# A change to a kernel

A Trainium2 kernel in Tile. Each change is traced through the code before it is run; then its result is given, and at the end why.

## The reference

~~~python
import numpy as np
def setup_inputs():
    batch, n_heads, seq, head_dim = (8, 8, 1024, 64)
    return {'x': np.random.randn(batch, n_heads, seq, head_dim).astype(np.float32), 'freqs': (1.0 / 10000 ** (2 * np.arange(head_dim // 2) / head_dim)).astype(np.float32), 'positions': np.arange(seq).astype(np.int32), 'scale': 0.5}
def reference(x: np.ndarray, freqs: np.ndarray, positions: np.ndarray, scale: float) -> np.ndarray:
    half = x.shape[-1] // 2
    scaled_positions = positions * scale
    angles = np.outer(scaled_positions, freqs)
    cos = np.cos(angles)
    sin = np.sin(angles)
    x_first, x_second = (x[:, :, :, :half].copy(), x[:, :, :, half:].copy())
    out_first = x_first * cos - x_second * sin
    out_second = x_first * sin + x_second * cos
    return np.concatenate([out_first, out_second], axis=-1).astype(np.float32)
import numpy as _np_drawn
_drawn = setup_inputs
def setup_inputs():
    _np_drawn.random.seed(35813958)
    return _drawn()
~~~

## The kernel

This version passes the check below.

~~~python
from contextlib import ExitStack
import numpy as np
import concourse.bass as bass
import concourse.tile as tile
from concourse import bass_utils, mybir
from concourse._compat import with_exitstack
FP32 = mybir.dt.float32
FP16 = mybir.dt.float16
I32 = mybir.dt.int32
AF = mybir.ActivationFunctionType
ALU = mybir.AluOpType
_MAGIC = 12582912.0
_TWO_PI_DN = float(np.float32(np.uint32(0x40C90FDA).view(np.float32)))
@with_exitstack
def kernel_body(
    ctx: ExitStack,
    tc: tile.TileContext,
    x: bass.AP,
    freqs: bass.AP,
    positions: bass.AP,
    scale: bass.AP,
    out: bass.AP,
):
    nc = tc.nc
    pin = tc.keep_in_program_order
    B, Hh, S, D = x.shape
    NBH = B * Hh
    half = D // 2
    P = nc.NUM_PARTITIONS
    HEADS = 16
    HP = P // HEADS
    K = S // HP
    N = K * D
    NU = NBH // HEADS
    KH = K // 2
    NH = KH * D
    K8 = S // P
    G = P // HP
    W = K8 * half
    assert S % HP == 0 and D == 2 * half and NBH % HEADS == 0 and G * K8 == K
    fscale = float(scale)
    xv = x.rearrange("b h s d -> (b h s d)").rearrange("(u p n) -> u p n", p=P, n=N)
    ov = out.rearrange("b h s d -> (b h s d)").rearrange("(u p n) -> u p n", p=P, n=N)
    consts = ctx.enter_context(tc.tile_pool(name="consts", bufs=1))
    tmp = ctx.enter_context(tc.tile_pool(name="tmp", bufs=1))
    psum = ctx.enter_context(tc.tile_pool(name="psum", bufs=1, space=bass.MemoryType.PSUM))
    spread = ctx.enter_context(tc.tile_pool(name="spread", bufs=3, space=bass.MemoryType.PSUM))
    xin = ctx.enter_context(tc.tile_pool(name="xin", bufs=1))
    xout = ctx.enter_context(tc.tile_pool(name="xout", bufs=3))
    X0f = xout.tile([P, N], FP32, tag="O")
    Q = NH // 2
    pin(nc.sync.dma_start(out=X0f[:, :Q], in_=xv[0][:, NH : NH + Q]))
    pos_i64 = consts.tile([P, K8], positions.dtype)
    pin(nc.scalar.dma_start(out=pos_i64, in_=positions.rearrange("(p k) -> p k", k=K8)))
    freq_row = consts.tile([1, half], FP32)
    pin(nc.scalar.dma_start(out=freq_row, in_=freqs[None, :]))
    pin(nc.scalar.dma_start(out=X0f[:, Q:NH], in_=xv[0][:, NH + Q :]))
    X = [xin.tile([P, K, 2, half], FP16, name=f"X{u}") for u in range(NU)]
    Xf = [t.rearrange("p k h j -> p (k h j)") for t in X]
    one = consts.tile([P, G, HP], FP16)
    sel = consts.tile([P, G, HEADS, HP], FP16)
    coef = consts.tile([1, P], FP32)
    quarter = consts.tile([P, 1], FP32)
    pin(nc.gpsimd.dma_start(out=Xf[0][:, :NH], in_=xv[0][:, :NH]))
    pin(nc.gpsimd.memset(coef, fscale / (2.0 * np.pi)))
    pin(nc.gpsimd.memset(quarter, np.pi / 2.0))
    pin(nc.gpsimd.memset(one, 0.0))
    pin(nc.gpsimd.affine_select(
        out=one, in_=one, compare_op=ALU.not_equal, fill=1.0, base=0,
        pattern=[[-1, G], [-G, HP]], channel_multiplier=1,
    ))
    for u in range(1, NU):
        pin(nc.gpsimd.dma_start(out=Xf[u], in_=xv[u]))
    pin(nc.vector.tensor_copy(out=sel, in_=one.unsqueeze(2).broadcast_to((P, G, HEADS, HP))))
    cfreq = psum.tile([P, half], FP32)
    nc.tensor.matmul(out=cfreq, lhsT=coef, rhs=freq_row, start=True, stop=True)
    posf = consts.tile([P, K8], FP32)
    pin(nc.vector.tensor_copy(
        out=posf, in_=pos_i64.bitcast(I32).rearrange("p (k t) -> p k t", t=2)[:, :, 0]
    ))
    y = tmp.tile([P, K8, half], FP32)
    pin(nc.vector.tensor_tensor(
        out=y,
        in0=posf.unsqueeze(2).broadcast_to((P, K8, half)),
        in1=cfreq.unsqueeze(1).broadcast_to((P, K8, half)),
        op=ALU.mult,
    ))
    m = tmp.tile([P, K8, half], FP32)
    pin(nc.vector.tensor_scalar(out=m, in0=y, scalar1=_MAGIC, scalar2=None, op0=ALU.add))
    r = tmp.tile([P, K8, half], FP32)
    pin(nc.vector.scalar_tensor_tensor(
        out=r, in0=m, scalar=_MAGIC, in1=y, op0=ALU.subtract, op1=ALU.subtract
    ))
    tab = consts.tile([P, 2, K8, half], FP16)
    pin(nc.scalar.activation(out=tab[:, 0], in_=r, func=AF.Sin, bias=0.0, scale=-_TWO_PI_DN))
    ra = tmp.tile([P, K8, half], FP32)
    pin(nc.vector.tensor_scalar(
        out=ra.bitcast(I32), in0=r.bitcast(I32), scalar1=0x7FFFFFFF, scalar2=None, op0=ALU.bitwise_and
    ))
    pin(nc.scalar.activation(out=tab[:, 1], in_=ra, func=AF.Sin, bias=quarter, scale=-_TWO_PI_DN))
    T = consts.tile([P, 2, K, half], FP16)
    for g in range(0, G, 2):
        ps = spread.tile([P, 2, 2, W], FP32, tag="g")
        for i in range(2):
            nc.tensor.matmul(
                out=ps[:, i].rearrange("p t w -> p (t w)"),
                lhsT=sel[:, g + i].rearrange("s h q -> s (h q)"),
                rhs=tab.rearrange("s t k j -> s (t k j)"),
                start=True, stop=True,
            )
        dst = T[:, :, g * K8 : (g + 2) * K8, :].rearrange("p t (i k) j -> p i t (k j)", i=2)
        if g in (0, 4):
            pin(nc.vector.tensor_copy(out=dst, in_=ps))
        else:
            pin(nc.scalar.copy(out=dst, in_=ps))
    pin(nc.scalar.copy(out=Xf[0][:, NH:], in_=X0f[:, :NH]))
    for u in range(NU):
        OUT = xout.tile([P, N], FP32, tag="O")
        for s in range(2):
            ks = slice(s * KH, (s + 1) * KH)
            ns = slice(s * NH, (s + 1) * NH)
            Xs = X[u][:, ks]
            sin_b = T[:, 0, ks].unsqueeze(2).broadcast_to((P, KH, 2, half))
            cos_b = T[:, 1, ks].unsqueeze(2).broadcast_to((P, KH, 2, half))
            pr = tmp.tile([P, KH, 2, half], FP16, tag="pr")
            pin(nc.vector.tensor_tensor(out=pr, in0=Xs, in1=sin_b, op=ALU.mult))
            pin(nc.vector.tensor_tensor(out=Xs, in0=Xs, in1=cos_b, op=ALU.mult))
            pin(nc.vector.tensor_tensor(
                out=Xs[:, :, 0, :], in0=Xs[:, :, 0, :], in1=pr[:, :, 1, :], op=ALU.subtract
            ))
            pin(nc.vector.tensor_tensor(
                out=Xs[:, :, 1, :], in0=pr[:, :, 0, :], in1=Xs[:, :, 1, :], op=ALU.add
            ))
            pin(nc.scalar.copy(out=OUT[:, ns], in_=Xf[u][:, ns]))
            if u in (0, NU - 1):
                pin(nc.sync.dma_start(out=ov[u][:, ns], in_=OUT[:, ns]))
        if u not in (0, NU - 1):
            pin(nc.gpsimd.dma_start(out=ov[u], in_=OUT))
_INS = ['x', 'freqs', 'positions', 'scale']
_OUTS = [((8, 8, 1024, 64), 'float32')]
_NUMBERS = {'scale': 0.5}
def kernel(**inputs):
    import numpy as _np
    import concourse.bacc as _bacc
    import concourse.tile as _tile
    from concourse import mybir as _mybir
    from concourse.bass_utils import run_bass_kernel_spmd as _run
    nc = _bacc.Bacc("TRN2", target_bir_lowering=False, num_devices=1)
    arrays, args = {}, []
    for name in _INS:
        if name in _NUMBERS:
            args.append(_NUMBERS[name])
            continue
        a = _np.ascontiguousarray(inputs[name])
        if a.dtype.kind in "iu":
            a = a.astype(_np.int64)
        arrays[f"in_{name}_dram"] = a
        args.append(nc.dram_tensor(f"in_{name}_dram", a.shape, _mybir.dt.from_np(a.dtype), kind="ExternalInput").ap())
    for i, (shape, dtype) in enumerate(_OUTS):
        dt = _mybir.dt.from_np(_np.dtype(dtype))
        args.append(nc.dram_tensor(f"out_{i}_dram", shape, dt, kind="ExternalOutput").ap())
    with _tile.TileContext(nc) as tc:
        kernel_body(tc, *args)
    r = _run(nc, [arrays], core_ids=[0])
    got = tuple(r.results[0][f"out_{i}_dram"] for i in range(len(_OUTS)))
    return got[0]
~~~

## The check

Each version is built for the chip and then run in the instruction-level simulator with its race detector on. The run must end, and the outputs must be finite and agree with the reference within bounds. A version can fail by a data race, a semaphore race, a deadlock, NaN or inf, wrong values, a read of memory that it has not written, or a refusal by the build. The simulator fills memory that was never written with NaN and refuses most reads of bytes that still belong to an earlier tile. Tile gives a tile its slot at its first write; tiles of one tag take their slots in the order in which the code first writes them, while other ready work may be reordered; a deadlock over slots is found when the kernel is built.

## Change 1, to the kernel above

~~~diff
--- before.py
+++ after.py
@@ -48,20 +48,19 @@
     xin = ctx.enter_context(tc.tile_pool(name="xin", bufs=1))
     xout = ctx.enter_context(tc.tile_pool(name="xout", bufs=3))
     X0f = xout.tile([P, N], FP32, tag="O")
-    Q = NH // 2
-    pin(nc.sync.dma_start(out=X0f[:, :Q], in_=xv[0][:, NH : NH + Q]))
+    Q = N // 4
+    pin(nc.sync.dma_start(out=X0f[:, :Q], in_=xv[0][:, N - Q :]))
     pos_i64 = consts.tile([P, K8], positions.dtype)
     pin(nc.scalar.dma_start(out=pos_i64, in_=positions.rearrange("(p k) -> p k", k=K8)))
     freq_row = consts.tile([1, half], FP32)
     pin(nc.scalar.dma_start(out=freq_row, in_=freqs[None, :]))
-    pin(nc.scalar.dma_start(out=X0f[:, Q:NH], in_=xv[0][:, NH + Q :]))
     X = [xin.tile([P, K, 2, half], FP16, name=f"X{u}") for u in range(NU)]
     Xf = [t.rearrange("p k h j -> p (k h j)") for t in X]
     one = consts.tile([P, G, HP], FP16)
     sel = consts.tile([P, G, HEADS, HP], FP16)
     coef = consts.tile([1, P], FP32)
     quarter = consts.tile([P, 1], FP32)
-    pin(nc.gpsimd.dma_start(out=Xf[0][:, :NH], in_=xv[0][:, :NH]))
+    pin(nc.gpsimd.dma_start(out=Xf[0][:, : N - Q], in_=xv[0][:, : N - Q]))
     pin(nc.gpsimd.memset(coef, fscale / (2.0 * np.pi)))
     pin(nc.gpsimd.memset(quarter, np.pi / 2.0))
     pin(nc.gpsimd.memset(one, 0.0))
@@ -113,7 +112,7 @@
             pin(nc.vector.tensor_copy(out=dst, in_=ps))
         else:
             pin(nc.scalar.copy(out=dst, in_=ps))
-    pin(nc.scalar.copy(out=Xf[0][:, NH:], in_=X0f[:, :NH]))
+    pin(nc.scalar.copy(out=Xf[0][:, N - Q :], in_=X0f[:, :Q]))
     for u in range(NU):
         OUT = xout.tile([P, N], FP32, tag="O")
         for s in range(2):
@@ -133,7 +132,8 @@
             ))
             pin(nc.scalar.copy(out=OUT[:, ns], in_=Xf[u][:, ns]))
             if u in (0, NU - 1):
-                pin(nc.sync.dma_start(out=ov[u][:, ns], in_=OUT[:, ns]))
+                eng = nc.gpsimd if (u, s) == (0, 1) else nc.sync
+                pin(eng.dma_start(out=ov[u][:, ns], in_=OUT[:, ns]))
         if u not in (0, NU - 1):
             pin(nc.gpsimd.dma_start(out=ov[u], in_=OUT))
 _INS = ['x', 'freqs', 'positions', 'scale']
~~~

### Trace

1. The hunks in order.
 - `Q = N // 4` replaces `NH // 2`, and the sync load now reads `xv[0][:, N - Q :]` into `X0f[:, :Q]` (tag "O").
 - The scalar-queue load into `X0f[:, Q:NH]` is removed.
 - The gpsimd load of `Xf[0]` widens from `:NH` to `: N - Q`.
 - The scalar copy now writes `Xf[0][:, N - Q :]` from `X0f[:, :Q]`.
 - For u=0, s=1 the store of `OUT[:, ns]` moves from `nc.sync` to `nc.gpsimd`.

2. Constants. B=8, Hh=8, S=1024, D=64, so NBH=64, half=32, P=128, HEADS=16, HP=8, K=128, N=8192, NU=4, KH=64, NH=4096. The old Q is 2048 and the new Q is 8192//4 = 2048. The sync load source is columns 6144:8192, 2048 wide, and the destination `X0f[:, :2048]` has the same width, fp32 on both sides, so no cast is asked of a HWDGE queue.

3. Does every column of `Xf[0]` get a writer, with the right data? The gpsimd load writes 0:6144 from source columns 0:6144. The copy writes 6144:8192 from X0f 0:2048, which holds source columns 6144:8192. The two ranges meet at 6144 with neither gap nor overlap, and the column mapping is the identity.

4. Does anything still read the X0f bytes whose load was removed? Columns 2048:4096 of X0f are now never written. The only reader of X0f is `in_=X0f[:, :Q]`, which stops at 2048. The old read to NH was replaced in the same diff, so no unwritten byte is read.

5. Legality of the widened load. Source fp32, destination fp16, issued by `nc.gpsimd`; the Trainium skill's DMA page allows a cast only on the SWDGE path, and this is that path. The loads for u=1..3 are 8192 wide per partition with the same cast, larger than 6144. Dim 0 is the 128 partitions and the free run is contiguous.

6. Readers of X0 in the loop. For u=0, s=0, `Xs` is k 0:64, columns 0:4096, all from the gpsimd load. For s=1 it is columns 4096:8192: 4096:6144 come from that load and 6144:8192 from the scalar copy. Might the vector multiply start with only one writer done? Both writers are recorded on the same tile through `Xf[0]`, and Tile derives the read-after-write waits for each, whatever the engine. The boundary 6144 is k=96, a whole row of 64 elements, but even a ragged edge would only change which accesses overlap.

7. The moved store. `eng` is `nc.gpsimd` only at (0,1). It reads `OUT[:, 4096:8192]` in SBUF and writes `ov[0][:, 4096:8192]`, fp32 to fp32. The writer of those bytes is `nc.scalar.copy(out=OUT[:, ns], ...)` just above, and the DMA depends on it as a traced read. The sync store for (0,0) covers columns 0:4096 of both OUT and `ov[0]`; the ranges are disjoint, so no order between the two queues is needed.

8. Slots of tag "O", bufs=3. First writes: X0f slot 0, OUT0 slot 1, OUT1 slot 2, OUT2 after X0f is released, OUT3 after OUT0 is released. X0f is released after its sync load and the scalar copy, which sits ahead of every OUT copy on the scalar queue. OUT0 now has readers on two queues, sync and gpsimd. A release depends on all accessors, so the first OUT3 copy waits for both DMAs to complete, not merely for their issue.

9. Could the new gpsimd position form a cycle? Pinned gpsimd order: load X0, memsets, select, loads X1, X2, X3, store (0,1), store OUT1, store OUT2. The loads go to separate bufs=1 tiles with distinct names and wait for no slot. Store (0,1) waits for the OUT0 second-half copy, which waits for vector work on X0 and T. T needs `sel`, made from `one`, whose gpsimd work comes earlier. OUT1 and OUT2 copies need no gpsimd store; OUT3 needs store (0,1), which needs nothing of u=3. Every edge points backward in program order.

10. The last trip. u=3 has s=0 and s=1 both on sync, since `(3, 1) == (0, 1)` is false. Trips u=1 and u=2 use one gpsimd store each as before. `ov` is fully written: u=0 by two halves, 1 and 2 whole, 3 by two halves.

11. Neighbours of the removed scalar DMA. The position and frequency loads before it stay. The wait that went with it belonged to the copy's read of X0f 2048:4096, and that read is gone too. SWDGE next to vector work may stall on the shared port, which costs time only. Values: columns 4096:6144 now round to fp16 in the DMA instead of on ScalarE, the same conversion the other units take; PSUM use is untouched.

12. Weighing. No fault was met. The riskiest new access is the gpsimd read of `OUT[:, 4096:8192]` against OUT3's reuse of that slot, closed by the release after all readers of `xout.tile([P, N], FP32, tag="O")`. The forecast is that the version passes.

Verdict before the run: it passes the check (chance of passing: 95 in 100).

### Result

The version passed the check. It also gave the right result on a Trainium2 chip.

## Why change 1 passed

A near version read memory that it had not written, or went out of bounds:

~~~text
RuntimeError: Attempt to read data for sbuf tensor prime_74 (id: 7) accessed memory that's uninitialized
~~~

From that version to this one:

~~~diff
--- before.py
+++ after.py
@@ -49,13 +49,10 @@
     xout = ctx.enter_context(tc.tile_pool(name="xout", bufs=3))
     X0f = xout.tile([P, N], FP32, tag="O")
-    Q = NH // 2
-    prime = tmp.tile([P, 2, 512], FP32)
-    pin(nc.scalar.dma_start(out=prime[:, 0], in_=prime[:, 1]))
-    pin(nc.sync.dma_start(out=X0f[:, :Q], in_=xv[0][:, NH : NH + Q]))
+    Q = N // 4
+    pin(nc.sync.dma_start(out=X0f[:, :Q], in_=xv[0][:, N - Q :]))
     pos_i64 = consts.tile([P, K8], positions.dtype)
     pin(nc.scalar.dma_start(out=pos_i64, in_=positions.rearrange("(p k) -> p k", k=K8)))
     freq_row = consts.tile([1, half], FP32)
     pin(nc.scalar.dma_start(out=freq_row, in_=freqs[None, :]))
-    pin(nc.scalar.dma_start(out=X0f[:, Q:NH], in_=xv[0][:, NH + Q :]))
     X = [xin.tile([P, K, 2, half], FP16, name=f"X{u}") for u in range(NU)]
     Xf = [t.rearrange("p k h j -> p (k h j)") for t in X]
@@ -64,5 +61,5 @@
     coef = consts.tile([1, P], FP32)
     quarter = consts.tile([P, 1], FP32)
-    pin(nc.gpsimd.dma_start(out=Xf[0][:, :NH], in_=xv[0][:, :NH]))
+    pin(nc.gpsimd.dma_start(out=Xf[0][:, : N - Q], in_=xv[0][:, : N - Q]))
     pin(nc.gpsimd.memset(coef, fscale / (2.0 * np.pi)))
     pin(nc.gpsimd.memset(quarter, np.pi / 2.0))
@@ -116,5 +113,5 @@
         else:
             pin(nc.scalar.copy(out=dst, in_=ps))
-    pin(nc.scalar.copy(out=Xf[0][:, NH:], in_=X0f[:, :NH]))
+    pin(nc.scalar.copy(out=Xf[0][:, N - Q :], in_=X0f[:, :Q]))
     for u in range(NU):
         OUT = xout.tile([P, N], FP32, tag="O")
@@ -136,5 +133,6 @@
             pin(nc.scalar.copy(out=OUT[:, ns], in_=Xf[u][:, ns]))
             if u in (0, NU - 1):
-                pin(nc.sync.dma_start(out=ov[u][:, ns], in_=OUT[:, ns]))
+                eng = nc.gpsimd if (u, s) == (0, 1) else nc.sync
+                pin(eng.dma_start(out=ov[u][:, ns], in_=OUT[:, ns]))
         if u not in (0, NU - 1):
             pin(nc.gpsimd.dma_start(out=ov[u], in_=OUT))
~~~

The easiest break was a read of staging bytes that no DMA fills. The change drops the scalar-queue load of `X0f[:, Q:NH]`, so columns 2048 to 4095 of `X0f` get no writer. `pin(nc.scalar.copy(out=Xf[0][:, N - Q :], in_=X0f[:, :Q]))` keeps it right: it reads only columns 0 to 2047, which the sync load fills from source columns 6144 to 8191. The widened gpsimd load fills `Xf[0]` columns 0 to 6143, so the two writers meet at 6144 and cover all 8192.

The near version shows the same rule broken elsewhere. Its `pin(nc.scalar.dma_start(out=prime[:, 0], in_=prime[:, 1]))` reads `prime[:, 1]`, and the printed lines show no write to it; the message names `prime_74` as uninitialized. This version has neither `prime` nor that DMA. The deciding rule is the stated check and the message: a DMA's or a copy's read of never-written SBUF is refused. The near version on a chip: not run.

The moved store reads `OUT[:, ns]` after the scalar copy of the same range; Tile orders them by the traced dependency.

The trace in hindsight. Steps 3 and 4 decided it: 6144 + 2048 = 8192 columns written, and the only `X0f` read stops at 2048. Steps 8 and 9 hold on recount: three "O" slots, with `OUT3` reusing the slot of `OUT0` after both of its stores, and no gpsimd store waits on a later unit. The pass agrees with steps 5 and 7 on the cast in the wider load and the split store.

To carry over. When a change drops one of several loads into a staging tile and moves the split point, check that every remaining read stops at the written columns and that the writers of the target still meet. Check that any DMA added as a primer has a written source.
